# A change to a kernel

A Trainium2 kernel in raw Bass. Each change is traced through the code before it is run; then its result is given, and at the end why.

## The inputs

From the reference program:

~~~python
D_MODEL = 1024
BATCH = 1
SEQ = 256
DEPTH = 2
EPS = 1e-6
GLA_HEADS = 4
GLA_DK = 128
GLA_DV = 256
GLA_GATE_RANK = 16
GLA_GATE_TAU = 16.0
GLA_CHUNK = 64
GLA_PROJ = GLA_HEADS * (2 * GLA_DK + 2 * GLA_DV) + GLA_GATE_RANK
SWA_HEADS = 16
SWA_KV_HEADS = 4
SWA_GROUP = SWA_HEADS // SWA_KV_HEADS
SWA_HEAD_DIM = 64
SWA_WINDOW = 128
SWA_BLOCK = 128
ROT_DIM = SWA_HEAD_DIM // 4
ROPE_THETA = 500000.0
PEER_HEADS = 8
PEER_N_KEYS = 128
PEER_EXPERTS = PEER_N_KEYS * PEER_N_KEYS
PEER_TOPK = 16
PEER_QDIM = 256
PEER_BLOCK = 128
CHUNK = 64
Q_BLOCK = 128
D_FF = 4 * D_MODEL
A_HEADS = 4
A_DQK = 128
A_DV = D_MODEL // A_HEADS
B_HEADS = 8
B_NOPE = 128
B_ROPE = 64
B_VDIM = D_MODEL // B_HEADS
B_QLORA = 384
B_KVLORA = 256
ROPE_THETA_2 = 10000.0
N_A = DEPTH // 2
N_B = DEPTH - N_A
A_PROJ = A_HEADS * (2 * A_DQK + A_DV) + D_MODEL + 2 * A_HEADS
_drawn_inputs = setup_inputs
def setup_inputs(seed=0):
    out = dict(first_inputs(seed))
    for name, value in second_inputs(seed + 1).items():
        if name != "x":
            out[name + "_2"] = value
    return out
def setup_inputs(seed=0):
    import zlib
    import numpy as np
    out = dict(_drawn_inputs(seed))
    spreads = {}
    factors = {'norm_g': 3.314,
     'gla_b_g2': 4.359,
     'gla_norm_g': 7.062,
     'kv_mod_b': 6.407,
     'kv_norm_g': 8.0,
     'swa_sinks': 8.0,
     'mod_b_2': 2.682,
     'norm_g_2': 3.094,
     'a_head_norm_2': 8.0,
     'b_q_norm_2': 8.0,
     'kv_mod_b_2': 8.0,
     'kv_norm_2': 8.0,
     'kv_lora_norm_2': 8.0}
    for name, (base, spread) in spreads.items():
        noise = np.random.default_rng([zlib.crc32(name.encode()), seed]).standard_normal(out[name].shape)
        drawn = base * np.exp(spread * noise) if base else spread * noise
        out[name] = __import__('jax').numpy.asarray(drawn.astype(out[name].dtype))
    for name, factor in factors.items():
        out[name] = (out[name] * factor).astype(out[name].dtype)
    return out
~~~

## The kernel

This version passes the check below. Parts that the changes do not touch are left out, as marked.

~~~python
from contextlib import ExitStack
import numpy as np
import concourse.bass as bass
from concourse import mybir
from concourse.alu_op_type import AluOpType as ALU
ACT = mybir.ActivationFunctionType
AX = mybir.AxisListType.X
F32 = mybir.dt.float32
I32 = mybir.dt.int32
U32 = mybir.dt.uint32
F32R = mybir.dt.float32r
FP16 = mybir.dt.float16
P = 128
D = 1024
DC = D // P
SEQ = 256
NT = SEQ // P
EPS = 1e-6
SLAB = 2048
RING = 2
ROUTE_RING = 4
BANK = 512
# ... lines 23 to 25 left out
CHUNK = 64
SWA_H, SWA_KV, SWA_D = 16, 4, 64
PEER_H, KEYS, TOPK = 8, 128, 16
# ... lines 29 to 42 left out
START = {}
# ... lines 44 to 101 left out
def build(nc, io, marks):
    new_marks = {}
    with ExitStack() as ctx:
# ... lines 105 to 124 left out
        gate = sb("gate", [P, KEYS * SEQ])
        ring = sb("ring", [P, RING, SLAB])
# ... lines 127 to 141 left out
        after = sb("after", [P, 2 * P])
# ... lines 143 to 151 left out
        split_hi = sb("split_hi", [P, 2, D], F32R)
        split_lo = sb("split_lo", [P, 2, D], F32R)
# ... lines 154 to 159 left out
        gate_hi = sb("gate_hi", [P, 2, SEQ], F32R)
        gate_lo = sb("gate_lo", [P, 2, SEQ], F32R)
        c_loop = sb("c_loop", [P, D])[:, :]
        mod_w = sb("mod_w", [P, 2, D])
        class Area:
            def __init__(self, buf, at=0):
                self.buf, self.at = buf, at
            def take(self, *shape):
                n = int(np.prod(shape))
                ap = self.buf[:, self.at:self.at + n]
                self.at += n
# ... lines 171 to 179 left out
        common = Area(gate)
# ... lines 181 to 184 left out
        LAYER = common.at
        assert (LAYER, LAYER - DC * SEQ) == (LAYER_AT, Y_AT)
        fin_row = yT.rearrange("p a b -> p (a b)")[:, 0:D]
        kept = gate[:, LAYER:LAYER + NT * D].rearrange("p (a b) -> p a b", a=NT)
        vector_steps, scalar_steps, tensor_steps, gpsimd_steps = (
            sem("vector_steps"), sem("scalar_steps"), sem("tensor_steps"), sem("gpsimd_steps"))
        slab_landed = [[sem(f"slab_landed{j}_{e}") for e in range(2)] for j in range(RING)]
        slab_used = sem("slab_used")
        hi_made, lo_made = sem("hi_made"), sem("lo_made")
        gate_lo_made = sem("gate_lo_made")
        hi_free, lo_free = sem("hi_free"), sem("lo_free")
        x_kept, x_back = sem("x_kept"), sem("x_back")
        sems = {"V": vector_steps, "A": scalar_steps, "T": tensor_steps, "G": gpsimd_steps, "S": slab_used, "L": lo_free}
# ... lines 198 to 228 left out
            def wait_ge(self, semaphore, value):
                if self.seen.get(id(semaphore), 0) < value:
                    self.seen[id(semaphore)] = value
                    self.eng.wait_ge(semaphore, value)
# ... lines 233 to 241 left out
        G0 = Area(gate, LAYER)
# ... lines 243 to 248 left out
        GLA_AT = G0.at
        shift_mod = Area(gate, GLA_AT).take(DC, D)
        c_row = gate[:, KEYS * SEQ - D:KEYS * SEQ]
        dkv_w = gate[:, DKV_AT:DKV_AT + DKV]
        qb_rope_w = gate[:, QB_ROPE_AT:QB_ROPE_AT + QB_ROPE]
# ... lines 254 to 256 left out
        c2_row = gate[0:1, GLA_AT + DC * D + 2 * D:GLA_AT + DC * D + 3 * D]
# ... lines 258 to 381 left out
        def row_scalar(a, name, bank):
            for n in range(2):
                a.wait_ge(*when(f"{name}.sum{n}"))
                nc.scalar.activation(row[:, n * BANK:(n + 1) * BANK], ps[:, bank + n, :], ACT.Copy) \
# ... lines 386 to 389 left out
        def stats_scalar(a, name, after, src=None, n=D, parts=NT):
# ... lines 391 to 415 left out
        def norm_scalar(a, name, after):
# ... lines 417 to 419 left out
            nc.scalar.activation(xn[:, 1, :], x[:, 1, :], ACT.Copy, scale=stat[:, 49:50]) \
# ... lines 421 to 448 left out
        def first_turned_scalar(a):
            shift = PLACE[MOD1[0] + SH1]
            for c in range(DC):
# ... lines 452 to 456 left out
                if c % 2:
                    a.wait_ge(*when(f"n1.T{c}"))
                    nc.scalar.activation(gla_hi[:, c - 1:c + 1, :].rearrange("p a b -> p (a b)"),
                                         hT[:, c - 1:c + 1, :].rearrange("p a b -> p (a b)"), ACT.Copy) \
# ... lines 461 to 502 left out
        def slab(t, s):
            for e in range(2):
                t.eng.wait_ge(slab_landed[s % RING][e], 16 * (s // RING + 1))
            return ring[:, s % RING, :]
        def gemm_T(t, name, weights, blocks, chunks, src, ready, bank=0, nbanks=4):
            per = min(blocks, 4 if chunks == 3 else SLAB // (chunks * P))
            for b in range(blocks):
                s = START[weights] + b // per
                w = slab(t, s) if b % per == 0 else ring[:, s % RING, :]
# ... lines 512 to 515 left out
                for c in range(chunks):
                    for mark in ready(c):
                        t.wait_ge(*when(mark))
                    at = (b % per) * chunks * P + c * P
                    ins = nc.tensor.matmul(ps[:, bk, (b % 2) * SEQ:(b % 2 + 1) * SEQ], w[:, at:at + P], src[:, c, :],
# ... lines 521 to 527 left out
        def gemm_M(t, name, weights, chunks, per, width, src, ready, bank=0, last_by_tile=False):
# ... lines 529 to 534 left out
            def product(c, nb, i):
                n = min(BANK, width - nb * BANK)
                at = (c % per) * width + nb * BANK
                s = START[weights] + c // per
                return nc.tensor.matmul(ps[:, bank + 2 * nb + i, 0:n], src[:, c, i * P:(i + 1) * P],
                                        ring[:, s % RING, at:at + n], start=(c == 0), stop=(c == chunks - 1))
# ... lines 541 to 579 left out
        def tile_gemm_M(t, name, weights, slabs, hi, lo, hi_mark, lo_mark, banks, width=D, last_by_tile=False):
# ... lines 581 to 585 left out
            kinds = ((split_hi, hi), (split_hi, lo), (split_lo, hi))
            def product(b, w, src, n, nb, i):
                at_ = n * width + nb * BANK
                if b == n == 0 and w is split_hi and src is hi:
                    for mark in read[banks[2 * nb + i]]:
                        t.wait_ge(*when(mark))
                return nc.tensor.matmul(ps[:, banks[2 * nb + i], :], src[:, b * per + n, i * P:(i + 1) * P],
                                        w[:, b % 2, at_:at_ + BANK], start=(b == n == 0 and w is split_hi and src is hi),
                                        stop=True, skip_group_check=True)
            def full(ins, nb, i):
                if (nb, i) == (nbs - 1, NT - 1):
                    new_marks[f"{name}.full{2 * nb + i}"] = ("L", 2 + TILE0[weights] + tiles)
                    ins.then_inc(lo_free, 1)
                else:
                    ins.then_inc(tensor_steps, t.step(f"{name}.full{2 * nb + i}"))
            def ready(b, w, src):
                tile = TILE0[weights] + b
                t.eng.wait_ge(lo_made if w is split_lo else hi_made, tile + 1)
                for n in range(per):
                    t.wait_ge(*when((lo_mark if src is lo else hi_mark)(b * per + n)))
            if last_by_tile:
                for kind in (((split_hi, hi), (split_lo, hi)), ((split_hi, lo),)):
                    for b in range(2):
                        for w, src in kind:
# ... lines 610 to 613 left out
                            if w is split_lo:
                                ins.then_inc(lo_free, 1)
                            elif src is lo:
                                ins.then_inc(hi_free, 1)
            for b in range(2 if last_by_tile else 0, tiles - (2 if last_by_tile else 0)):
                for w, src in kinds:
                    ready(b, w, src)
                    if b == tiles - 1 and w is split_lo:
                        break
                    for n in range(per):
                        for nb in range(nbs):
                            for i in range(NT):
                                if b < tiles - 1 or n < per - 1 or src is hi:
                                    ins = product(b, w, src, n, nb, i)
                                if w is split_lo and n == nb == i == 0:
                                    ins.then_inc(hi_free, 1)
                if b < tiles - 1:
                    ins.then_inc(lo_free, 1)
            if not last_by_tile:
                b, n, end = tiles - 1, per - 1, (nbs - 1, NT - 1)
                places = [(nb, i) for nb in range(nbs) for i in range(NT)]
                for m in range(n):
                    for nb, i in places:
                        product(b, split_lo, hi, m, nb, i)
                for nb, i in places[:-1]:
                    product(b, split_lo, hi, n, nb, i)
                for nb, i in places:
                    ins = product(b, split_hi, lo, n, nb, i)
                    if (nb, i) != end:
                        full(ins, nb, i)
                ins.then_inc(hi_free, 1)
                full(product(b, split_lo, hi, n, *end), *end)
            if last_by_tile:
                for b in (tiles - 2, tiles - 1):
                    for w, src in kinds:
                        ready(b, w, src)
                        for nb in range(nbs):
                            ins = product(b, w, src, 0, nb, 0)
                            if b == tiles - 1 and w is split_lo:
                                full(ins, nb, 0)
                for nb in range(nbs):
                    for b in (tiles - 2, tiles - 1):
                        for w, src in kinds:
                            ins = product(b, w, src, 0, nb, 1)
                            if nb == nbs - 1 and src is lo:
                                ins.then_inc(hi_free, 1)
                        if nb == nbs - 1 and b == tiles - 2:
                            ins.then_inc(lo_free, 1)
                    full(ins, nb, 1)
        def turned_hi_scalar(a, name, dst, bank=0):
            for b in range(DC // 2):
                a.wait_ge(*when(f"{name}.turned{b}"))
                nc.scalar.activation(dst[:, 2 * b:2 * b + 2, :].rearrange("p a b -> p (a b)"), ps[:, bank + b, :], ACT.Copy) \
# ... lines 667 to 696 left out
        def stat_col(s, kind, i, nb=0):
# ... lines 698 to 724 left out
        def tile_norm_scalar(a, name, x_name, between=None):
            tile_squares_scalar(a, name, 1, x_name, between)
            a.wait_ge(*when(f"{name}.rstd1"))
            nc.scalar.activation(xn[:, 1, half(1)], x[:, 1, half(1)], ACT.Copy, scale=stat_col(1, "rstd", 1)) \
# ... lines 729 to 745 left out
        def added_vector(v, name, i, nb, returned=0, rstd=None):
# ... lines 747 to 898 left out
        S1 = Area(gate, GLA_AT)
# ... lines 900 to 911 left out
        assert S1.at == GLA_LO_AT
        o_ = S1.take(NT, D)
        assert S1.at <= KEYS * SEQ
# ... lines 915 to 1000 left out
        def gla_scalar(a):
            a.wait_ge(*when("gl.full"))
            nc.scalar.activation(glT[0:16, :], ps[0:16, 4, 0:SEQ], ACT.Copy).then_inc(scalar_steps, a.step("glT"))
            splits_scalar(a, "gla_qk", 0, 2)
            def out(g):
                a.wait_ge(*when(f"gla_qk.full{g}"))
                dst = (q if g < 2 else k)[:, 2 * (g % 2):2 * (g % 2) + 2, :].rearrange("p a b -> p (a b)")
                nc.scalar.activation(dst, ps[:, g, :], ACT.Copy).then_inc(scalar_steps, a.step(f"gla_qk.out{g}"))
# ... lines 1009 to 1034 left out
            for g in range(4):
                a.wait_ge(*when(f"gla_v.full{g}"))
                nc.scalar.activation(v_[:, g % 2, (g // 2) * BANK:(g // 2 + 1) * BANK], ps[:, g, :], ACT.Copy) \
                    .then_inc(scalar_steps, a.step(f"gla_v.out{g}"))
            for i in range(NT):
                a.wait_ge(*when(f"gla.kd_turned{i}"))
                nc.scalar.activation(kd[:, i, :, :].rearrange("p a b -> p (a b)"), ps[:, 4 + i, :], ACT.Copy) \
# ... lines 1042 to 1049 left out
            for i in range(NT):
                for g in range(2):
# ... lines 1052 to 1057 left out
                    nc.scalar.activation(o_[:, i, g * BANK:(g + 1) * BANK], ps[:, bk, :], ACT.Copy) \
# ... lines 1059 to 1062 left out
        def gla_vector(v):
# ... lines 1064 to 1147 left out
            for n in range(NCH - 1):
                bk = 4 + 2 * (n % 2)
                v.wait_ge(*when(f"gla.kv{n}"))
                for h in range(H_GLA):
# ... lines 1152 to 1154 left out
                    else:
                        at = (n + 1) * CHUNK - 1
                        ins = nc.vector.scalar_tensor_tensor(out=state[:, n, h, :], in0=state[:, n - 1, h, :],
                                                             scalar=e_pos[:, h, at:at + 1], in1=src,
# ... lines 1159 to 1182 left out
        scores = gate[:, SCORES:].rearrange("p (t g n) -> p t g n", t=NT, g=2 * PEER_H)
        peer_qT = gate[:, 80 * SEQ:(80 + 2 * PEER_H) * SEQ].rearrange("p (g n) -> p g n", g=2 * PEER_H)
# ... lines 1185 to 1189 left out
        B = Area(small, A.at)
# ... lines 1191 to 1200 left out
        assert A.at <= 4224
# ... lines 1202 to 1214 left out
        assert A.at <= 4224
# ... lines 1216 to 1221 left out
        assert B.at <= 4224
        def split_gemm_T(t, name, weights, blocks, hi, lo, nbanks=4, source=None):
            for b in range(blocks):
# ... lines 1225 to 1230 left out
                t.eng.wait_ge(hi_made, tile + 1)
                tile = TILE0[weights] + b
                def passes(w, part, src, chunks=range(DC)):
                    for c in chunks:
                        t.wait_ge(*when(f"{source or name}.{part}{c}"))
                        ins = nc.tensor.matmul(out, w[:, b % 2, c * P:(c + 1) * P], src[:, c, :],
                                               start=(c == 0 and w is split_hi and src is hi),
                                               stop=(c == DC - 1 and w is split_lo))
                        if b and c == 0 and w is split_lo:
                            ins.then_inc(hi_free, 1)
                    return ins
                passes(split_hi, "hi", hi)
                if b:
                    passes(split_hi, "lo", lo)
                t.eng.wait_ge(lo_made, tile + 1)
                if b:
                    passes(split_lo, "hi", hi).then_inc(lo_free, 1)
                else:
                    passes(split_lo, "hi", hi, range(DC - 1))
                    passes(split_hi, "lo", lo).then_inc(hi_free, 1)
                    passes(split_lo, "hi", hi, range(DC - 1, DC)).then_inc(lo_free, 1)
                if b % 2:
                    new_marks[f"{name}.full{b // 2}"] = ("L", 2 + tile + 1)
                    free[bk] = [f"{name}.out{b // 2}"]
        def peer_score_tensor(t, l):
            split_gemm_T(t, f"pq{l}", f"peer_q{l}", 2 * PEER_H, hT_hi, hT_lo)
            for i in range(NT):
                for g in range(2 * PEER_H):
                    bk = 4 + (4 * i + g // 4) % 4
                    if g % 4 == 0:
                        for mark in free[bk]:
                            t.wait_ge(*when(mark))
                        t.wait_ge(*when(f"pq{l}.out{min(7, 2 * (g // 4) + 1)}"))
                    ins = nc.tensor.matmul(ps[:, bk, (g % 4) * KEYS:(g % 4 + 1) * KEYS], peer_qT[:, g, i * P:(i + 1) * P],
                                           subk[:, l, g % 2, :], start=True, stop=True)
                    if g % 4 == 3:
                        ins.then_inc(tensor_steps, t.step(f"sc{l}.full{i}{g // 4}"))
                        free[bk] = [f"sc{l}.out{i}{g // 4}"]
            for b in range(4):
                for mark in free[b]:
                    t.wait_ge(*when(mark))
            first_tile = TILE0[f"u{l}"]
            def u_slab(i, j):
                t.eng.wait_ge(u_drained, i * 8 + (l * 68 + j + 1))
                for e in range(2):
                    tile = first_tile + 2 * j + e
                    out = ps[:, j % 4, e * SEQ:(e + 1) * SEQ]
                    t.eng.wait_ge(hi_made, i * 16 + (tile + 1))
                    for part in (hT_hi, hT_lo):
                        for c in range(DC):
                            nc.tensor.matmul(out, split_hi[:, e, c * P:(c + 1) * P], part[:, c, :],
                                             start=(part is hT_hi and c == 0), stop=False)
                    t.eng.wait_ge(lo_made, i * 16 + (tile + 1))
                    for c in range(DC):
                        ins = nc.tensor.matmul(out, split_lo[:, e, c * P:(c + 1) * P], hT_hi[:, c, :],
                                               start=False, stop=(c == DC - 1))
                        if c == 0:
                            ins.then_inc(hi_free, 1)
                    ins.then_inc(lo_free, 1)
            with t.eng.Fori(0, PAIRED_FROM // 8) as i:
                for j in range(8):
                    u_slab(i, j)
            def paired_tile(i, j, e):
                tile = first_tile + 2 * j + e
                bank = (2 * j + e) % 4
                t.eng.wait_ge(hi_made, i * 16 + (tile + 1))
                for c in range(DC):
                    nc.tensor.matmul(ps[:, bank, :].rearrange("p (a n) -> p a n", a=2), split_hi[:, e, c * P:(c + 1) * P],
                                     h_parts[:, :, c, :], start=(c == 0), stop=False, skip_group_check=True)
                t.eng.wait_ge(lo_made, i * 16 + (tile + 1))
                for c in range(DC):
                    ins = nc.tensor.matmul(ps[:, bank, SEQ:2 * SEQ], split_lo[:, e, c * P:(c + 1) * P], hT_hi[:, c, :],
                                           start=False, stop=(c == DC - 1), skip_group_check=True)
                    if c == 0:
                        ins.then_inc(hi_free, 1)
                ins.then_inc(lo_free, 1)
            t.eng.wait_ge(u_drained, l * 68 + PAIRED_FROM + 2)
            for slab in range(PAIRED_FROM, 64):
                if slab == TURN_AT:
                    peer_turn_tensor(t, l)
                if slab >= ROUTES_FROM:
                    routes_group_tensor(t, 2 * l * GROUPS + slab - ROUTES_FROM)
                t.eng.wait_ge(u_added, l * PAIRED + slab - PAIRED_FROM + 1)
                if slab == PAIRED_FROM + 1:
                    t.eng.wait_ge(u_drained, l * 68 + PAIRED_FROM + 4)
                for e in range(2):
                    paired_tile(slab // 8, slab % 8, e)
            t.seen.clear()
        def split_hi_scalar(a, name, i, j, e, per=4):
# ... lines 1320 to 1331 stand in the diff
                    tile = TILE0[name] + 2 * j + e
                    g.wait_ge(lo_made, tile)
                    g.wait_ge(hi_made, tile + 1)
                    g.wait_ge(lo_free, tile + 1)
                    nc.gpsimd.tensor_tensor(split_lo[:, e, :], ring[:, (START[name] + j) % RING, e * D:(e + 1) * D],
                                            split_hi[:, e, :].bitcast(F32), ALU.subtract).then_inc(lo_made, 1)
        def routes_gpsimd(g, l):
            g.eng.wait_ge(routes_cleared[l], 16 * CLEARS)
            routes = io["routes"][l].rearrange("a p t -> (a p t)").unsqueeze(1)
            for b in range(BATCHES):
                g.wait_ge(*when(f"weights{l}.{b}"))
                for hh in range(PER):
                    g.wait_ge(routes_added, 16 * TOPK * ((l * BATCHES + b) * PER + hh))
                    for k in range(TOPK):
                        n = hh * TOPK + k
                        g.eng.indirect_dma_start(
                            out=routes,
                            out_offset=bass.IndirectOffsetOnAxis(ap=r_index[:, b, n:n + 1].bitcast(U32), axis=0),
                            in_=r_weight[:, b, n:n + 1], in_offset=None, compute_op=ALU.add) \
                            .then_inc(routes_added, 16)
            g.wait_ge(routes_added, 16 * HK * (l + 1))
            g.wait_ge(*when(f"sel{l}.turned"))
            for slab in range(ROUTE_RING):
                g.eng.dma_start(route_in[slab], routes_of(l, slab)).then_inc(first_routes_landed, 16)
        def routes_of(l, slab):
            return io["routes"][l][2 * slab:2 * slab + 2].rearrange("a p t -> p a t")
        def route_load_scalar(a, l, slab):
            a.eng.dma_start(route_in[slab % ROUTE_RING], routes_of(l, slab)).then_inc(route_landed[slab % ROUTE_RING], 16)
        def split_lo_vector(v, name, i, j, e):
            tile = TILE0[name] + 2 * j + e
            v.eng.wait_ge(hi_made, i * 16 + (tile + 1))
            v.eng.wait_ge(lo_free, i * 16 + (tile + 1))
            if name in ("v0", "v1"):
                nc.vector.tensor_tensor(gate_lo[:, e, :], at(gate, i, 16 * SEQ, (2 * j + e) * SEQ, SEQ),
                                        gate_hi[:, e, :].bitcast(F32), ALU.subtract).then_inc(gate_lo_made, 1)
            nc.vector.tensor_tensor(split_lo[:, e, :], ring[:, (START[name] + j) % RING, e * D:(e + 1) * D],
                                    split_hi[:, e, :].bitcast(F32), ALU.subtract).then_inc(lo_made, 1)
        def peer_score_scalar(a, l):
            tile_norm_scalar(a, f"n2_{l}", ("gla_out", "swa_out")[l],
                             lambda: split_hi_scalar(a, f"peer_q{l}", 0, 0, 0))
            a.wait_ge(x_kept, 64 * (l + 1))
            for c in range(DC):
                chunk_scalar(a, f"n2_{l}", hT_hi, c, 4, scale_c, MOD1[l] + SH2, f"pq{l}.hi{c}")
            split_hi_scalar(a, f"peer_q{l}", 0, 0, 1)
            for g in range(8):
                for e in range(2):
                    if g < 7:
                        split_hi_scalar(a, f"peer_q{l}", 0, g + 1, e)
                a.wait_ge(*when(f"pq{l}.full{g}"))
                nc.scalar.activation(peer_qT[:, 2 * g:2 * g + 2, :].rearrange("p a b -> p (a b)"),
                                     ps[:, g % 4, :], ACT.Copy).then_inc(scalar_steps, a.step(f"pq{l}.out{g}"))
            for j in range(4):
                nc.scalar.activation(stat[:, 60 + j:61 + j], zeros[:, 0:1], ACT.Copy).then_inc(u_drained, 1)
            for i in range(NT):
                if i:
                    for e in range(2):
                        split_hi_scalar(a, f"u{l}", 0, 0, e, 8)
                    if l:
                        a.wait_ge(*when(f"side{SIDE.index(MOD1[1] + G2) * DC + DC - 1}"))
                    else:
                        a.eng.wait_ge(first_mod_used, FIRST_CHUNKS + (FIRST_STRIPS - 2) * DC)
                for g in range(4):
                    a.wait_ge(*when(f"sc{l}.full{i}{g}"))
                    nc.scalar.activation(scores[:, i, 4 * g:4 * g + 4, :].rearrange("p a b -> p (a b)"),
                                         ps[:, 4 + g, :], ACT.Copy).then_inc(scalar_steps, a.step(f"sc{l}.out{i}{g}"))
            def drain(i, j):
                a.eng.wait_ge(lo_free, i * 16 + (TILE0[f"u{l}"] + 2 * j + 4))
                nc.scalar.activation(at(gate, i, 16 * SEQ, 2 * j * SEQ, 2 * SEQ), ps[:, j % 4, :], ACT.Gelu) \
                    .then_inc(u_drained, 1)
            def late_copy(i, j):
                a.eng.wait_ge(lo_free, i * 16 + (TILE0[f"u{l}"] + 2 * j + 4))
                a.eng.wait_ge(u_drained, i * 8 + (l * 68 + j + 4))
                bank = 2 * (j % 2)
                nc.scalar.activation(u_part[:, :, :], ps[:, bank:bank + 2, 0:SEQ], ACT.Copy).then_inc(u_copied, 1)
            def late_gelu(i, j):
                a.eng.wait_ge(u_added, i * 8 + (l * PAIRED + j - PAIRED_FROM + 3))
                nc.scalar.activation(at(gate, i, 16 * SEQ, 2 * j * SEQ, 2 * SEQ),
                                     u_part[:, :, :].rearrange("p a n -> p (a n)"), ACT.Gelu).then_inc(u_drained, 1)
            def weights_exp(b):
                a.wait_ge(*when(f"chosen{l}.{b}"))
# ... lines 1412 to 1431 left out
            slot = START[f"v{l}"] % RING
            def first_hi(e):
                a.eng.wait_ge(slab_landed[slot][e], 16 * (START[f"v{l}"] // RING + 1))
                a.eng.wait_ge(hi_free, first_tile + e + 1)
                nc.scalar.activation(split_hi[:, e, :], ring[:, slot, e * D:(e + 1) * D], ACT.Copy).then_inc(hi_made, 1)
# ... lines 1437 to 1440 left out
            a.eng.wait_ge(hi_free, first_tile + 2)
            for e in range(2):
                nc.scalar.activation(gate_hi[:, e, :], gate[:, e * SEQ:(e + 1) * SEQ], ACT.Copy) \
                    .then_inc(scalar_steps, a.step(f"v{l}.gate_hi{e}"))
# ... lines 1445 to 1540 left out
        def hot_merge_vector(v, n):
            odd, g = n // GROUPS % 2, n % GROUPS
            v.eng.wait_ge(routes_full, n + 1)
            dst = gate[:, :].rearrange("p (n t) -> p n t", t=SEQ)[:, odd * HALF:(odd + 1) * HALF,
# ... lines 1545 to 1679 left out
        def at(ap2d, i, step, off, n):
            if isinstance(i, int):
                return ap2d[:, i * step + off:i * step + off + n]
            return ap2d[:, bass.ds(i * step + off, n)]
        def routes_merge_vector(v, l, slab):
# ... lines 1685 to 1689 left out
            dst = gate[:, 2 * slab * SEQ:(2 * slab + 2) * SEQ].rearrange("p (a t) -> p a t", t=SEQ)[:, :, 0:P]
# ... lines 1691 to 1697 left out
        def first_slab_vector(v, l):
            first_tile, slot = TILE0[f"v{l}"], START[f"v{l}"] % RING
            def less(e):
                v.eng.wait_ge(hi_made, first_tile + e + 1)
                v.eng.wait_ge(lo_free, first_tile + e + 1)
                nc.vector.tensor_tensor(split_lo[:, e, :], ring[:, slot, e * D:(e + 1) * D],
                                        split_hi[:, e, :].bitcast(F32), ALU.subtract).then_inc(lo_made, 1)
            less(0)
            for e in range(2):
                v.wait_ge(*when(f"v{l}.gate_hi{e}"))
                nc.vector.tensor_tensor(gate_lo[:, e, :], gate[:, e * SEQ:(e + 1) * SEQ],
                                        gate_hi[:, e, :].bitcast(F32), ALU.subtract).then_inc(gate_lo_made, 1)
            u_sum_vector(v, l, PAIRED - 1)
            less(1)
        STRIP_CHUNKS = [[0], [1], [2], [3, 4], [5], [6], [7], []]
        def strip_part_vector(v, l, i, j):
            for k in STRIP_CHUNKS[j]:
                strip_chunk_vector(v, l, i - 4, k)
            if j == 7:
                strip_store_vector(v, l, i - 4)
        def peer_routes_vector(v, l):
            groups = (2 * l + 1) * GROUPS
            routes_merge_vector(v, l, 0)
            first_slab_vector(v, l)
            routes_group_vector(v, groups)
            routes_merge_vector(v, l, 1)
            for slab in range(1, 64):
                if slab < 63:
                    routes_merge_vector(v, l, slab + 1)
                if slab < 32 and slab % 2 == 0:
                    routes_group_vector(v, groups + slab // 2)
                for e in range(2):
                    split_lo_vector(v, f"v{l}", slab // 8, slab % 8, e)
                if slab < 32 and slab % 2:
                    if slab == 1:
                        v.eng.wait_ge(u_drained, (l + 1) * 68)
                    hot_merge_vector(v, groups + slab // 2)
                if slab >= 32:
                    strip_part_vector(v, l, slab // 8, slab % 8)
                if slab == 31:
                    v.eng.wait_ge(lo_free, TILE0[f"v{l}"] + 2 + LAYER // SEQ)
                    if l == 0:
                        first_strip_made(v, G2)
                    row_from_col(v, f"g2_{l}", modc[:, PLACE[MOD1[l] + G2], :], 5, "V")
                if slab == 57:
                    row_store(v, f"g2_{l}", 5)
                if l and slab == 58:
                    row_from_col(v, "fin", col("fin"), 5, "V")
                if l and slab == 61:
                    row_store(v, "fin", 5, fin_row)
            v.seen.clear()
        def peer_out_tensor(t, l):
            first_tile = TILE0[f"v{l}"]
            def first_slab():
                for e in range(2):
                    t.eng.wait_ge(hi_made, first_tile + e + 1)
                    t.wait_ge(*when(f"v{l}.gate_hi{e}"))
                    for nb in range(2):
                        if e == 0:
                            t.eng.wait_ge(u_added, (l + 1) * PAIRED + 1 + nb)
                        for w, g in ((split_hi, gate_hi), (split_hi, gate_lo), (split_lo, gate_hi)):
                            if g is gate_lo:
                                t.eng.wait_ge(gate_lo_made, TILES * l + e + 1)
                            if w is split_lo:
                                t.eng.wait_ge(lo_made, first_tile + e + 1)
                            for n in range(NT):
                                ins = product(e, w, g, n, nb, e == 0 and (w, g) == (split_hi, gate_hi))
                                if nb and g is gate_lo and n == NT - 1:
                                    ins.then_inc(hi_free, 1)
                    ins.then_inc(lo_free, 1)
            def body(i):
                for j in range(8):
                    if isinstance(i, int) and i == j == 0:
                        first_slab()
                        continue
                    if isinstance(i, int) and i < 4 and j % 2:
                        routes_group_tensor(t, (2 * l + 1) * GROUPS + 4 * i + j // 2)
                    if l and isinstance(i, int) and (i, j) == (7, 4):
                        row_from_col(t, "fin", None, 5, "T")
                    if isinstance(i, int) and i == j == 7:
                        last_slab()
                        continue
                    tile = first_tile + 2 * j
                    def four(e, w, g, frees=None):
                        for n in range(NT):
                            for nb in range(2):
                                ins = product(e, w, g, n, nb)
                        if frees is not None:
                            ins.then_inc(frees, 1)
                    for e in range(2):
                        t.eng.wait_ge(hi_made, i * 16 + (tile + e + 1))
                        four(e, split_hi, gate_hi)
                    for e in range(2):
                        t.eng.wait_ge(gate_lo_made, i * 16 + (TILES * l + 2 * j + e + 1))
                        four(e, split_hi, gate_lo, hi_free)
                        t.eng.wait_ge(lo_made, i * 16 + (tile + e + 1))
                        four(e, split_lo, gate_hi, lo_free)
            def product(e, w, g, n, nb, opens=False):
                return nc.tensor.matmul(ps[:, 2 * nb + n, :], g[:, e, n * P:(n + 1) * P],
                                        w[:, e, nb * BANK:(nb + 1) * BANK],
                                        start=opens, stop=True, skip_group_check=True)
            def last_slab():
                kinds = ((split_hi, gate_hi), (split_hi, gate_lo), (split_lo, gate_hi))
                for e in range(2):
                    tile = first_tile + TILES - 2 + e
                    t.eng.wait_ge(hi_made, tile + 1)
                    t.eng.wait_ge(gate_lo_made, TILES * (l + 1) - 1 + e)
                    for w, g in kinds:
                        if w is split_lo:
                            t.eng.wait_ge(lo_made, tile + 1)
                        for nb in range(2):
                            ins = product(e, w, g, 0, nb)
                            if e and w is split_lo:
                                ins.then_inc(tensor_steps, t.step(f"peer{l}.res.full{2 * nb}"))
                for nb in range(2):
                    for e in range(2):
                        for w, g in kinds:
                            ins = product(e, w, g, 1, nb)
                            if nb and g is gate_lo:
                                ins.then_inc(hi_free, 1)
                        if nb:
                            ins.then_inc(lo_free, 1)
                    if nb == 0:
                        ins.then_inc(tensor_steps, t.step(f"peer{l}.res.full1"))
            for i in range(4):
                body(i)
            with t.eng.Fori(4, 7) as i:
                body(i)
            t.seen.clear()
            row_from_col(t, f"g2_{l}", None, 5, "T")
            body(7)
            t.seen.clear()
            new_marks[f"peer{l}.full"] = new_marks[f"peer{l}.res.full3"] = ("L", 2 + first_tile + TILES)
            for b in range(4):
                free[b] = [f"peer{l}.res.out{b}"]
        def peer_out_scalar(a, l):
            for slab in range(1, 64):
                if slab == 32:
                    a.eng.wait_ge(banks_free, (2 * l + 2) * GROUPS + 2)
                a.wait_ge(routes_merged, 64 * l + slab + 1)
                if slab + ROUTE_RING < 64:
                    route_load_scalar(a, l, slab + ROUTE_RING)
                for e in range(2):
                    split_hi_scalar(a, f"v{l}", slab // 8, slab % 8, e, 8)
                if slab == 2:
                    if l == 0:
                        trig_scalar(a)
                    table_ahead_scalar(a, ACT.Sqrt)
            a.seen.clear()
        def peer_out_vector(v, l):
            v.eng.wait_ge(strip_stored, (l + 1) * LOOP_STRIPS + 1)
            tile_residual_vector(v, f"peer{l}.res", ("n1_1", "fin")[l], (1, 0)[l], returned=l + 1)
        def double_norm_vector(v, name, gain, sc, sh, gain2, sc2, bank, strips):
            tile_norm_vector(v, name)
            for s in strips:
                side_strip_made(v, s)
            scale_vector(v, name, scale_c2, gain2, sc2)
            scale_vector(v, f"{name}.own", scale_c, gain, sc)
            v.wait_ge(vector_steps, v.n)
            for c in range(DC):
                chunk_vector(v, name, hT, c, bank, scale_c, sh, f"{name}.T{c}")
        def rope_vector(v, buf, i, half, off, tmp):
            heads = buf.shape[1]
            x1, x2 = buf[:, :, 0:half], buf[:, :, half:2 * half]
            s, c = (trig[:, n, i, off:off + half].unsqueeze(1).to_broadcast([P, heads, half]) for n in range(2))
            t4 = [tmp[:, n * heads * half:(n + 1) * heads * half].rearrange("p (h d) -> p h d", h=heads)
                  for n in range(4)]
            v.wait_ge(vector_steps, v.n)
            for dst, a, b in zip(t4, (x1, x2, x2, x1), (c, s, c, s)):
                nc.vector.tensor_tensor(dst, a, b, ALU.mult).then_inc(vector_steps, v.step())
            v.wait_ge(vector_steps, v.n)
            nc.vector.tensor_tensor(x1, t4[0], t4[1], ALU.subtract).then_inc(vector_steps, v.step())
            nc.vector.tensor_tensor(x2, t4[2], t4[3], ALU.add).then_inc(vector_steps, v.step())
        def copy_scalar(a, name, dsts, bank, func=ACT.Copy, width=BANK):
            for n, dst in enumerate(dsts):
                a.wait_ge(*when(f"{name}.full{n}"))
                nc.scalar.activation(dst, ps[:, bank(n), 0:width], func) \
                    .then_inc(scalar_steps, a.step(f"{name}.out{n}"))
        def token_tiles(buf, width=D):
            return [buf[:, n % 2, (n // 2) * BANK:min(width, (n // 2 + 1) * BANK)]
# ... lines 1878 to 2034 left out
        W = Area(gate, LAYER)
# ... lines 2036 to 2041 left out
        assert W.at == SWA_OWN_AT
        swa = Attention("swa", SWA_H, W, (6, 7, 0, 1, 2, 3, 4, 5))
        assert W.at <= KEYS * SEQ
        assert W.at == SWA_KV_AT
        part_tmp = gate[:, W.at + DC * SEQ:W.at + DC * SEQ + 2 * SEQ].rearrange("p (a b) -> p a b", a=2)
        assert W.at + DC * SEQ + 2 * SEQ <= KEYS * SEQ - 2 * D
# ... lines 2048 to 2185 left out
        L = Area(gate, LAYER)
# ... lines 2187 to 2199 left out
        ml_tmp = gate[:, L.at + 2 * DC * SEQ:L.at + 3 * DC * SEQ].rearrange("p (a b) -> p a b", a=DC)
        assert L.at == ML_AT and L.at + 3 * DC * SEQ <= KEYS * SEQ - 3 * D
        assert L.at <= KEYS * SEQ
# ... lines 2203 to 2242 left out
        def mlstm_scalar(a):
# ... lines 2244 to 2254 left out
            for n in range(4):
# ... lines 2256 to 2260 left out
                nc.scalar.activation((ml_q, ml_k)[n // 2][:, 2 * (n % 2):2 * (n % 2) + 2, :].rearrange("p a b -> p (a b)"),
                                     ps[:, n, :], ACT.Copy).then_inc(scalar_steps, a.step(f"ml_qk.out{n}"))
# ... lines 2263 to 2409 left out
        MLP = Area(gate, LAYER)
        hid = MLP.take(4, 2 * SEQ)
        assert MLP.at <= MLP_ROOM
# ... lines 2413 to 2419 left out
        def mlp_tensor(t, l):
# ... lines 2421 to 2424 left out
            def first_tile_tensor(tile, out):
                t.eng.wait_ge(hi_made, tile + 1)
                def passes(w, part, src, chunks):
                    for c in chunks:
                        t.wait_ge(*when(f"m2_{l}.{part}{c}"))
                        ins = nc.tensor.matmul(out, w[:, 0, c * P:(c + 1) * P], src[:, c, :],
                                               start=(c == 0 and w is split_hi and src is mlp_hi),
                                               stop=(c == DC - 1 and w is split_lo))
                    return ins
                t.eng.wait_ge(lo_made, tile + 1)
                for c in range(DC):
                    passes(split_hi, "hi", mlp_hi, range(c, c + 1))
                    if c < DC - 1:
                        passes(split_lo, "hi", mlp_hi, range(c, c + 1))
                passes(split_hi, "lo", mlp_lo, range(DC)).then_inc(hi_free, 1)
                passes(split_lo, "hi", mlp_hi, range(DC - 1, DC)).then_inc(lo_free, 1)
            def ffn1_step(i):
                for j in range(4):
                    t.eng.wait_ge(mlp_drained, i * 4 + (l * 20 + j + 1))
                    for e in range(2):
# ... lines 2445 to 2449 left out
                        t.eng.wait_ge(hi_made, i * 8 + (tile + 1))
                        for part in (mlp_hi, mlp_lo):
                            for c in range(DC):
                                nc.tensor.matmul(out, split_hi[:, e, c * P:(c + 1) * P], part[:, c, :],
                                                 start=(part is mlp_hi and c == 0), stop=False)
                        t.eng.wait_ge(lo_made, i * 8 + (tile + 1))
                        for c in range(DC):
                            ins = nc.tensor.matmul(out, split_lo[:, e, c * P:(c + 1) * P], mlp_hi[:, c, :],
                                                   start=False, stop=(c == DC - 1))
                            if c == 0:
                                ins.then_inc(hi_free, 1)
                        ins.then_inc(lo_free, 1)
# ... lines 2462 to 2468 left out
            def product(first, e, w, h, c0, n, nb):
                return nc.tensor.matmul(ps[:, 4 + 2 * nb + n, :], h[:, c0, n * P:(n + 1) * P],
                                        w[:, e, nb * BANK:(nb + 1) * BANK],
                                        start=(first and h is hid_hi and w is split_hi),
                                        stop=True, skip_group_check=True)
            kinds = ((split_hi, hid_hi), (split_hi, hid_lo), (split_lo, hid_hi))
            def step(i):
                for j in range(4):
# ... lines 2477 to 2480 left out
                    for e in range(2):
                        tile = TILE0[f"ffn2_{l}"] + 2 * j + e
                        c0 = 2 * j + e
                        t.eng.wait_ge(hi_made, i * 8 + (tile + 1))
                        for w, h in kinds:
                            if w is split_lo:
                                t.eng.wait_ge(lo_made, i * 8 + (tile + 1))
                            for nb in range(2):
                                for n in range(NT):
                                    ins = product(i == 0 and c0 == 0, e, w, h, 8 * i + c0, n, nb)
                                    if w is split_lo and nb == 0 and n == 0:
                                        ins.then_inc(hi_free, 1)
                        ins.then_inc(lo_free, 1)
            def last_slab(c0):
                for e in range(2):
                    tile = TILE0[f"ffn2_{l}"] + c0 + e
                    t.eng.wait_ge(hi_made, tile + 1)
                    for w, h in kinds:
                        if w is split_lo:
                            t.eng.wait_ge(lo_made, tile + 1)
                        for nb in range(2):
                            ins = product(False, e, w, h, c0 + e, 0, nb)
                            if e and w is split_lo:
                                ins.then_inc(tensor_steps, t.step(f"f2_{l}.full{2 * nb}"))
                for nb in range(2):
                    for e in range(2):
                        for w, h in kinds:
                            ins = product(False, e, w, h, c0 + e, 1, nb)
                            if nb and h is hid_lo:
                                ins.then_inc(hi_free, 1)
                        if nb:
                            ins.then_inc(lo_free, 1)
# ... lines 2513 to 2523 left out
        def mlp_scalar(a, l, after_):
            for j in range(4):
                nc.scalar.activation(stat[:, 60 + j:61 + j], zeros[:, 0:1], ACT.Copy).then_inc(mlp_drained, 1)
# ... lines 2527 to 2530 left out
            def drain(i, j):
                a.eng.wait_ge(lo_free, i * 8 + (TILE0[f"ffn1_{l}"] + 2 * j + 4))
# ... lines 2533 to 2542 left out
            for j in range(4):
# ... lines 2544 to 2546 left out
                if j:
                    a.eng.wait_ge(lo_free, TILE0[f"ffn1_{l}"] + 2 * j + 2)
                    nc.scalar.activation(hid[:, j - 1, :], ps[:, j - 1, :], ACT.Relu).then_inc(mlp_drained, 1)
            for j in range(4):
                for e in range(2):
                    split_hi_scalar(a, f"ffn1_{l}", 1, j, e)
                if j == 0:
                    a.eng.wait_ge(lo_free, TILE0[f"ffn1_{l}"] + 10)
# ... lines 2555 to 2571 left out
        def mlp_vector(v, l):
# ... lines 2573 to 2591 left out
            def less(i, j, e):
                tile = TILE0[f"ffn1_{l}"] + 2 * j + e
                v.eng.wait_ge(hi_made, i * 8 + (tile + 1))
                v.eng.wait_ge(lo_free, i * 8 + (tile + 1))
                nc.vector.tensor_tensor(split_lo[:, e, :], ring[:, (START[f"ffn1_{l}"] + j) % RING, e * D:(e + 1) * D],
                                        split_hi[:, e, :].bitcast(F32), ALU.subtract).then_inc(lo_made, 1)
# ... lines 2598 to 2623 left out
        M_ = Area(gate, LAYER)
# ... lines 2625 to 2640 left out
        assert M_.at <= QB_ROPE_AT
# ... lines 2642 to 2684 left out
        def mla_scalar(a):
# ... lines 2686 to 2690 left out
            for i in range(NT):
                a.wait_ge(*when(f"dkv.full{i}"))
                nc.scalar.activation(ckv[:, i, LORA_KV:], ps[:, 6 + i, LORA_KV:LORA_KV + ROPE], ACT.Copy) \
# ... lines 2694 to 2779 left out
        def _(sp):
# ... lines 2781 to 2800 left out
            for k, (a, end, tiles) in enumerate(spans):
                for s in (a, a + 1):
                    for e in range(2):
                        if k:
                            before, _, tiles_before = spans[k - 1]
                            sp.wait_ge(*used_up(before, tiles_before, s - RING - before, e))
                        sp.dma_start(ring[:, s % RING, halves[e]], io["stream"][s, :, halves[e]]) \
                            .then_inc(slab_landed[s % RING][e], 16)
# ... lines 2809 to 2817 left out
                if end - a > 4:
                    def pair(i):
                        for j in range(RING):
                            for e in range(2):
                                sp.wait_ge(*used_up(a, tiles, i * RING + (j - RING), e))
                                sp.dma_start(ring[:, (a + j) % RING, halves[e]],
                                             io["stream"][bass.ds(i * RING + (a + j), 1), :, halves[e]]
                                             .rearrange("a p n -> (a p) n")) \
                                    .then_inc(slab_landed[(a + j) % RING][e], 16)
                    if a == START["u0"]:
# ... lines 2828 to 2831 left out
                        with sp.Fori(1 + CLEARS // 2, (end - a) // RING) as i:
                            pair(i)
                    else:
                        with sp.Fori(1, (end - a) // RING) as i:
                            pair(i)
                for s in range(a + ((end - a) // RING * RING if end - a > 4 else RING), end):
                    for e in range(2):
                        sp.wait_ge(*used_up(a, tiles, s - RING - a, e))
                        sp.dma_start(ring[:, s % RING, halves[e]], io["stream"][s, :, halves[e]]) \
                            .then_inc(slab_landed[s % RING][e], 16)
# ... lines 2842 to 2847 left out
        def _(pool):
            g = Steps(pool, "G")
            constants_gpsimd(g)
            for free_at_first in (hi_free, lo_free, banks_free, u_added):
# ... lines 2852 to 2859 left out
            for l in range(2):
# ... lines 2861 to 2871 left out
                pool.wait_ge(lo_free, TILE0[f"v{l}"] + 2 + (LAYER + NT * D) // SEQ)
# ... lines 2873 to 2929 left out
        per = 4 if k == LORA_Q else SLAB // b.shape[2]
# ... lines 2931 to 3014 left out
~~~

## The check

Each version is built for the chip and then run in the instruction-level simulator with its race detector on. The run must end, and the outputs must be finite and agree with the reference within bounds. A version can fail by a data race, a semaphore race, a deadlock, NaN or inf, wrong values, a read of memory that it has not written, or a refusal by the build. The simulator fills memory that was never written with NaN and refuses most reads of bytes that still belong to an earlier tile. The race detector takes semaphore waits and drains, with what follows from them, as order. Queue order serves between TensorE's matmuls and transposes, except in the row-tile case below; on another engine it does not order a compute instruction's write after an earlier compute instruction's read, whatever the distance. It also counts as data races, when nothing orders them, two engines on one PSUM bank and 32-partition quadrant, reads included; two matmuls from different row tiles of one tiling mode into one bank and quadrant; and two Pool instructions in which different Q7 cores both read or both write the same 16 partitions, the cores being counted from each operand's start partition. A wait on an engine's compute instruction covers its earlier compute instructions. Most reads of SBUF or PSUM bytes last written under another tensor's name are refused, padding included.

## Change 1, to the kernel above

~~~diff
--- before.py
+++ after.py
@@ -1320,12 +1320,13 @@
             tile = TILE0[name] + 2 * j + e
             s = START[name] + j
             slot = s % RING
+            a.eng.wait_ge(slab_landed[slot][e], i * (8 * per) + 16 * (s // RING + 1))
+            a.eng.wait_ge(hi_free, i * (2 * per) + (tile + 1))
+            ins = nc.scalar.activation(split_hi[:, e, :], ring[:, slot, e * D:(e + 1) * D], ACT.Copy)
             if name in ("v0", "v1"):
                 a.eng.wait_ge(lo_free, i * (2 * per) + (tile + 1))
-                nc.scalar.activation(gate_hi[:, e, :], at(gate, i, 2 * per * SEQ, (2 * j + e) * SEQ, SEQ), ACT.Copy)
-            a.eng.wait_ge(slab_landed[slot][e], i * (8 * per) + 16 * (s // RING + 1))
-            a.eng.wait_ge(hi_free, i * (2 * per) + (tile + 1))
-            nc.scalar.activation(split_hi[:, e, :], ring[:, slot, e * D:(e + 1) * D], ACT.Copy).then_inc(hi_made, 1)
+                ins = nc.scalar.activation(gate_hi[:, e, :], at(gate, i, 2 * per * SEQ, (2 * j + e) * SEQ, SEQ), ACT.Copy)
+            ins.then_inc(hi_made, 1)
         def split_lo_gpsimd(g, name, slabs):
             for j in range(slabs):
                 for e in range(2):
~~~

### Trace

1. Inventory of the one hunk, in `split_hi_scalar`.
   - The waits on `slab_landed[slot][e]` and `hi_free`, and the `split_hi[:, e, :]` activation, move above the `if name in ("v0", "v1")` block.
   - In that block the `lo_free` wait and the `gate_hi[:, e, :]` activation now follow.
   - `hi_made` is incremented once, on the last activation issued: `gate_hi` for v0/v1, `split_hi` otherwise.
   - Shapes, indices and wait values are unchanged.

2. Other names (peer_q, u, ffn1). With the `if` false, the sequence is slab wait, `hi_free` wait, `split_hi` activation with `.then_inc(hi_made, 1)`. This is identical to before, so only v0 and v1 are affected.

3. Does `hi_made` still announce both buffers? For v it sits on the `gate_hi` activation, issued after the `split_hi` one on ScalarE. The check says a wait on an engine's compute instruction covers its earlier compute instructions. PE and VectorE, waiting `hi_made >= tile + 1`, therefore see both. The count remains one per tile.

4. Can the new wait order lock? Write T = `first_tile`. Slab 2, e=0 is tile T+4. Both waits ask for T+5; with two credits initially, that means tiles through T+2 have finished. The PE body for slab 1 needs `hi_made` for T+2 and T+3, then `gate_lo_made`, then `lo_made`. ScalarE makes T+2 and T+3 before it waits for T+4. For e=1, tile T+5 needs T+3, which also depends on nothing later. No cycle appears, in the last trip either.

5. Is overwriting `gate_hi` safe? Its readers for tile t-2 are the PE products and VectorE's `gate_lo` subtraction. The last PE reader is `four(e, split_lo, gate_hi, lo_free)`, and that comes after the `gate_lo_made` wait. The `lo_free` wait still stands directly before the `gate_hi` activation, so this access is closed.

6. What now protects `split_hi`? Previously two waits preceded its write, `lo_free` and `hi_free`; now only `hi_free` and the slab wait do. It has two readers: PE, and VectorE through `nc.vector.tensor_tensor(split_lo[:, e, :], ring[...], split_hi[:, e, :].bitcast(F32), ALU.subtract).then_inc(lo_made, 1)`. Does `hi_free` cover the VectorE read?

7. First trip: slab 1, e=0, tile T+2, waits `hi_free >= T+3`, so tile T has been released. In `first_slab` the release is on `nb and g is gate_lo and n == NT - 1`, hence in nb=1. The nb=0 pass has already executed `t.eng.wait_ge(lo_made, first_tile + e + 1)`. The VectorE read of tile T is covered, and likewise T+1 for e=1. Slab 1 is safe.

8. Next trip: slab 2, e=0, tile T+4, overwrites `split_hi[:, 0, :]`, last filled for tile T+2. It waits `hi_free >= T+5`, meaning T+2 was released. In `body` the release is `four(e, split_hi, gate_lo, hi_free)`, and only afterwards comes `t.eng.wait_ge(lo_made, i * 16 + (tile + e + 1))`. For this tile, PE has waited before the release only on `hi_made` and `gate_lo_made`. In `split_lo_vector`, the `gate_lo` instruction with `gate_lo_made` is issued before the `split_lo` subtraction. So T+2's `hi_free` can arrive while VectorE still reads `split_hi[:, 0, :]`.

9. Could another wait in ScalarE's path order it?
   - `a.wait_ge(routes_merged, 64 * l + slab + 1)` for slab 2 concerns `routes_merge_vector(v, l, 2)`, issued in VectorE's slab 1 trip before `split_lo_vector` for slab 1; it comes too early.
   - The slab wait for slab 2 guards ring slot reuse, with `s - RING` naming slab 0 of v; the body of `used_up` is left out, but its argument names the earlier slab.
   - The preceding ScalarE trip, T+3, waits `lo_free >= T+4`, which reaches tile T+1 only.
   - `lo_free >= T+5` would cover it, since PE waits for `lo_made` first, but it now follows the write.

10. A middle trip, slab 20, and the last, slab 63, use the same `hi_free` count from the preceding slab's `body` order, with the same gap. For e=1, `hi_free` of the preceding odd tile likewise fires before its `lo_made` wait. The previous `lo_free` wait reaches only the even tile.

11. Weighing: the write to `split_hi` and VectorE's read of it, on different engines, have no ordering path at slab 2 of v0. An ordering-based detector should flag this whatever the timing. Wrong `split_lo` values would be a consequence only if the write actually lands early, so they rank lower. No deadlock or build refusal was found. The forecast is a data race on `split_hi`.

Verdict before the run: it fails with a data race (chance of passing: 5 in 100).

### Result

The version failed with a data race.

~~~text
RaceCondition: Single-core race (core 0)
WRITE(split_hi) without proper synchronization with prior op READ(split_hi) which is DVE instruction #946, but this WRITE is only synchronized with DVE instructions through #945.
Prior Instruction I-8655 : DVE TensorTensor out=[dt.float32r@split_lo_set:[[2048, 128], [1, 1024]]] in=[dt.float32@ring_set+2048:[[4096, 128], [1, 1024]], dt.float32@split_hi_set:[[2048, 128], [1, 1024]]] op=AluOpType.subtract  update:S[lo_made]++1
Current Instruction I-3476 : ACT Activation wait:S[hi_free]>=181 out=[dt.float32r@split_hi_set:[[2048, 128], [1, 1024]]] in=[dt.float32@ring_set:[[4096, 128], [1, 1024]], 0, 1, 0] func=ActivationFunctionType.Copy 
~~~

## Why change 1 failed

Another version passed the same check. Against the failing version:

~~~diff
--- before.py
+++ after.py
@@ -1779,20 +1779,21 @@
                         last_slab()
                         continue
                     tile = first_tile + 2 * j
-                    def four(e, w, g, frees=None):
+                    def four(e, w, g):
                         for n in range(NT):
                             for nb in range(2):
                                 ins = product(e, w, g, n, nb)
-                        if frees is not None:
-                            ins.then_inc(frees, 1)
+                                if n == 0 and nb == 0 and w is split_lo:
+                                    ins.then_inc(hi_free, 1)
+                        return ins
                     for e in range(2):
                         t.eng.wait_ge(hi_made, i * 16 + (tile + e + 1))
                         four(e, split_hi, gate_hi)
                     for e in range(2):
                         t.eng.wait_ge(gate_lo_made, i * 16 + (TILES * l + 2 * j + e + 1))
-                        four(e, split_hi, gate_lo, hi_free)
+                        four(e, split_hi, gate_lo)
                         t.eng.wait_ge(lo_made, i * 16 + (tile + e + 1))
-                        four(e, split_lo, gate_hi, lo_free)
+                        four(e, split_lo, gate_hi).then_inc(lo_free, 1)
             def product(e, w, g, n, nb, opens=False):
                 return nc.tensor.matmul(ps[:, 2 * nb + n, :], g[:, e, n * P:(n + 1) * P],
                                         w[:, e, nb * BANK:(nb + 1) * BANK],
~~~

The change lets ScalarE overwrite `split_hi[:, e, :]` after waiting only for the slab and `hi_free`; the `lo_free` wait that used to stand in front now follows. From slab 2 on, that `hi_free` count is reached in `body` by `four(e, split_hi, gate_lo, hi_free)`, issued before `t.eng.wait_ge(lo_made, ...)`. VectorE does `gate_lo` first, then the `split_lo` subtraction that reads `split_hi`.

So `hi_free` carries order only through the `gate_lo` subtraction (likely DVE #945), not the read, #946. The operands fit: the read takes `ring_set+2048`, slot 1, e=0, and the write takes slot 0, e=0, of a following slab. That it is slab 2 of v0 is likely, since `TILE0` is not printed.

In the kernel before the change, `lo_free` preceded the `split_hi` write and is released only after PE's `lo_made` wait.

The repair puts the `hi_free` increment on the first `split_lo` matmul, after that wait. `hi_free` then implies the VectorE read is done, and, since TensorE matmuls complete in program order (skill page), the `split_hi` matmuls too. It is a cure, with one increment per tile as before.

The deciding rule is that engines are ordered only through semaphores (skill page). The page calls such unsynchronised access a real hazard, so a chip could compute `split_lo` from the `split_hi` of the tile two later, which goes into the same half; the timing there is not run.

The trace in hindsight. Step 8 decided it: release before PE's `lo_made` wait, with VectorE's `split_lo` subtraction after `gate_lo`. The message's #945 and #946 fit that order.

No step that the verdict rests on proved false. Step 6 miscounts in passing: the slab wait stood before the `split_hi` write earlier too, so three waits became two, and the one lost is `lo_free`, as it says. Recounted: with two credits, `hi_free >= T+5` means tiles through T+2 released; `hi_free >= T+3` means T; T+3's `lo_free >= T+4` reaches T+1. Step 7's exemption of slab 1 holds, because the nb=0 pass of `first_slab` waits for `lo_made` before the nb=1 release.

Step 9 rested partly on the left-out `used_up`. The result settles that doubt for the reported pair: nothing ordered the write after #946. No second fault was named.

To carry over. When a buffer's overwrite is moved ahead of one of two release waits, list every reader of the buffer on each engine and check that the remaining semaphore's increment covers each of them, here VectorE's read, by the `lo_made` wait before it, as well as the matmuls, by TensorE's program order.
